# A change to a kernel

A Trainium2 kernel in Tile. Each change is traced through the code before it is run; then its result is given, and at the end why.

## The inputs

From the reference program:

~~~python
D_MODEL = 1024
BATCH = 1
SEQ = 256
DEPTH = 4
N_MIXERS = 3
RET_HEADS = 4
RET_DK = D_MODEL // RET_HEADS
RET_DV = 2 * RET_DK
RET_CHUNK = 128
GN_EPS = 1e-5
LRU_WIDTH = (5 * D_MODEL) // 4
LRU_BLOCKS = 10
LRU_BLOCK_DIM = LRU_WIDTH // LRU_BLOCKS
CONV_WIDTH = 4
LRU_C = 8.0
MLA_HEADS = 8
MLA_NOPE = 128
MLA_ROPE = 64
MLA_V = 128
MLA_Q_RANK = 384
MLA_KV_RANK = 256
ATTN_BLOCK = 128
D_FF = 4 * D_MODEL
ROPE_BASE = 10000.0
LN_EPS = 1e-5
RMS_EPS = 1e-6
ALPHA = (2.0 * DEPTH) ** 0.25
BETA = (8.0 * DEPTH) ** -0.25
N_RET = (DEPTH + 2) // 3
N_LRU = (DEPTH + 1) // 3
N_MLA = DEPTH // 3
DEPTH_2 = 1
GRID_W = 64
DILATED_GROUPS = ((128, 1), (512, 4), (2048, 16))
N_GROUPS_A = len(DILATED_GROUPS)
HEADS_PER_GROUP_A = 8
HEAD_DIM_A = 64
N_HEADS_A = N_GROUPS_A * HEADS_PER_GROUP_A
GROUP_WIDTH_A = HEADS_PER_GROUP_A * HEAD_DIM_A
A_QKV_WIDTH = 3 * N_HEADS_A * HEAD_DIM_A
BAND_BLK = 64
N_HEADS_B = 8
N_KV_B = 2
GQA_GROUP_B = N_HEADS_B // N_KV_B
HEAD_DIM_B = 128
def setup_inputs(seed=0):
    out = dict(first_inputs(seed))
    for name, value in second_inputs(seed + 1).items():
        if name != "x":
            out[name + "_2"] = value
    return out
def setup_inputs(seed=0):
    import zlib
    import numpy as np
    out = dict(_drawn_inputs(seed))
    spreads = {}
    factors = {'ret_gn_g': 8.0,
     'lru_conv_b': 8.0,
     'lru_b_a': 8.0,
     'lru_b_x': 8.0,
     'mla_q_norm': 8.0,
     'mla_kv_norm': 8.0,
     'mla_w_uq': 3.061,
     'mix_norm_2': 6.994,
     'b_gate_2': 8.0,
     'q_norm_2': 8.0,
     'k_norm_2': 8.0,
     'ffn2_norm_2': 2.87}
    for name, (base, spread) in spreads.items():
        noise = np.random.default_rng([zlib.crc32(name.encode()), seed]).standard_normal(out[name].shape)
        drawn = base * np.exp(spread * noise) if base else spread * noise
        out[name] = __import__('jax').numpy.asarray(drawn.astype(out[name].dtype))
    for name, factor in factors.items():
        out[name] = (out[name] * factor).astype(out[name].dtype)
    return out
~~~

## The kernel

This version passes the check below. Parts that the changes do not touch are left out, as marked.

~~~python
from contextlib import ExitStack
import numpy as np
import concourse.bass as bass
import concourse.tile as tile
from concourse import mybir
from concourse._compat import with_exitstack
F32 = mybir.dt.float32
F32R = mybir.dt.float32r
I32 = mybir.dt.int32
AF = mybir.ActivationFunctionType
ALU = mybir.AluOpType
AX = mybir.AxisListType
PSUM = bass.MemoryType.PSUM
DRAM = bass.MemoryType.DRAM
P = 128
S = 256
D = 1024
KD = D // P
# ... lines 19 to 27 left out
SPLIT_AHEAD = 5
# ... lines 29 to 85 left out
        for step, j in LRU_STEPS:
# ... lines 87 to 186 left out
def _consts():
# ... lines 188 to 213 left out
    for k, v in c.items():
        part = 2 if k.startswith("ax") else 1 if k in ("dec", "cmask") else 0
        off[k] = (part, sum(a.shape[1] for a in arrs[part]), v.shape[1])
        arrs[part].append(v.astype(np.float32))
    arr = [np.ascontiguousarray(np.concatenate(a, 1)) for a in arrs]
    hot = []
    for dil, odd in ((1, 0), (1, 1), (4, 0), (16, 0)):
# ... lines 221 to 224 left out
        hot.append(np.concatenate([oh.astype(np.float32),
# ... lines 226 to 230 left out
def kernel_body(ctx, tc, d, out, dbg=None):
    nc = tc.nc
    ctx.enter_context(tc.manual_schedule())
    nv, ns, ng, nt = nc.vector, nc.scalar, nc.gpsimd, nc.tensor
    const = ctx.enter_context(tc.tile_pool(name="const", bufs=1))
    rawp = ctx.enter_context(tc.tile_pool(name="rawp", bufs=RAW_BUFS))
# ... lines 237 to 240 left out
    sm = ctx.enter_context(tc.tile_pool(name="sm", bufs=4))
    accp = ctx.enter_context(tc.tile_pool(name="accp", bufs=1, space=PSUM))
    pp = ctx.enter_context(tc.tile_pool(name="pp", bufs=4, space=PSUM))
    drp = ctx.enter_context(tc.tile_pool(name="drp", bufs=1, space=DRAM))
    def stt(o, a, s, b, op0, op1):
        nv.scalar_tensor_tensor(out=o, in0=a, scalar=s, in1=b, op0=op0, op1=op1)
    def tt(o, a, b, op, eng=None):
        (eng or nv).tensor_tensor(out=o, in0=a, in1=b, op=op)
    def ts2(o, a, s1, s2, op0, op1):
        nv.tensor_scalar(out=o, in0=a, scalar1=s1, scalar2=s2, op0=op0, op1=op1)
    def ts1(o, a, s1, op0):
        nv.tensor_scalar(out=o, in0=a, scalar1=s1, scalar2=None, op0=op0)
    def act(o, i, f, **kw):
        ns.activation(out=o, in_=i, func=f, **kw)
    def mm(o, a, b, start, stop):
        nt.matmul(out=o, lhsT=a, rhs=b, start=start, stop=stop)
    MUL, ADD, SUB, MAX = ALU.mult, ALU.add, ALU.subtract, ALU.max
    def psb(name="pp"):
        return pp.tile([P, 512], F32, tag="pp", name=name)
    def split(src, h, l):
        ns.copy(out=h, in_=src)
        tt(l, src, h.bitcast(F32), SUB)
    seg_off = {}
    offs = []
    for e in STREAM:
# ... lines 266 to 272 stand in the diff
        n_split = min(n_split, st["base"] + HL_BUFS)
        while True:
            k = st["dma"]
            held = [st["split"]] + st["whole"] + [n for n, _ in st["late"] or ()]
            if k < n_dma and k - min(held) < RAW_BUFS:
                c = _width(STREAM[k])
                t = rawp.tile([P, CMAX], F32, tag="raw", name="raw")
# ... lines 280 to 294 left out
            if k in WHOLE:
                st["hl"][k] = t[:, :c]
                st["whole"].append(k)
# ... lines 298 to 300 left out
            ns.copy(out=hl[:, 0, :c], in_=t[:, :c])
            low = (hl[:, 1, :c], t[:, :c], hl[:, 0, :c].bitcast(F32), SUB)
            if st["late"] is None or k < st["soon"]:
                tt(*low)
            else:
# ... lines 306 to 311 stand in the diff
        if st["late"]:
            st["late"] = st["late"][n:]
    def low_parts(late, soon=0):
        st["soon"] = st["i"] + soon
        old, st["late"] = st["late"] or [], [] if late else None
        for k, low in old:
            if late and k >= st["soon"]:
                st["late"].append((k, low))
            else:
                tt(*low)
# ... lines 322 to 324 left out
            st["base"] = st["i"]
    def get(name):
        i = st["i"]
        e = STREAM[i]
        assert e[1] == name, (i, e, name)
# ... lines 330 to 335 stand in the diff
            return hl
        c, kk = _width(e), e[4]
        return [hl[:, n, :c].rearrange("p (k w) -> p k w", k=kk) for n in range(2)]
    def ws(ps, ch, xT, kk, c0=0, first=True, last=True):
        h, l = ch
        for k in range(kk):
            w = slice(c0, c0 + P)
            mm(ps, h[:, k, w], xT[:, k, 0, :], first and k == 0, False)
            mm(ps, h[:, k, w], xT[:, k, 1, :], False, False)
            mm(ps, l[:, k, w], xT[:, k, 0, :], False, last and k == kk - 1)
    def ws2(bank, ch, xT, kk, c0=0):
        h, l = ch
        w = slice(c0, c0 + P)
        for k in range(kk):
            mm(bank, h[:, k, w], xT[:, k], k == 0, False)
            mm(bank[:, :S], l[:, k, w], xT[:, k, 0, :], False, k == kk - 1)
    def ws2_sum(bank, o):
        nv.tensor_reduce(out=o, in_=bank.rearrange("p (a n) -> p n a", a=2), axis=AX.X, op=ADD)
    def xs(ps, ch, xT, t, k0, kk, first, last, w0=0, w=None):
# ... lines 355 to 361 left out
    def xs_front(items, xT, after=None):
        pin(True)
        low_parts(True)
        chs = [get(item[0]) for item in items]
        def part(t, c, passes):
            tok = slice(t * P, (t + 1) * P)
            _, k0, kk, outs, last = items[c]
# ... lines 369 to 373 left out
        for t in range(2):
            for c in range(len(chs)):
                part(t, c, ((0, 0), (1, 0)))
                if t == 0 and c >= len(chs) - 2:
                    yield
# ... lines 379 to 403 left out
    def down_tail(acc, get_item, n_items, perm=False):
# ... lines 405 to 407 left out
        for t in range(2):
            tok = slice(t, S, 2) if perm else slice(t * P, (t + 1) * P)
            for n in range(2):
                w = slice(n * 512, (n + 1) * 512)
                for j, (hid, (h, l)) in enumerate(items):
                    if t == 1 and n == 1 and j >= n_items - 2:
# ... lines 414 to 416 left out
                        yield acc[t]
# ... lines 418 to 421 left out
            yield acc[t]
        pin(False)
    def front(names, xT, banks, done, stops=(2, 4)):
        pin(True)
        low_parts(True)
        out = [(get(name), banks()) for name in names]
        for g in range(2):
            for n, (ch, ps) in enumerate(out):
                for k in range(4 * g, 4 * g + 4):
                    mm(ps[:, 0:S], ch[0][:, k], xT[:, k, :, 0:P], k == 0, False)
                if g == 1 and n in stops:
                    yield
        low_next(2)
        for ch, ps in out:
            for k in range(4):
                mm(ps[:, S:2 * S], ch[0][:, k], xT[:, k, :, P:S], False, False)
        for n, (ch, ps) in enumerate(out):
# ... lines 439 to 441 left out
            for k in range(KD):
                mm(v[:, :, 0], ch[1][:, k], xT[:, k, 0, :].rearrange("p (t n) -> p t n", t=2),
                   False, k == KD - 1)
            if n == len(out) - 3:
                low_parts(False)
            else:
                low_next(1)
            done(n, ps)
            st["base"] += 1
# ... lines 451 to 460 stand in the diff
            n[0] += 1
            if n[0] > 2:
                return psb("fr")
            tag = f"a0{n[0] - 1}"
# ... lines 465 to 486 left out
    nv.memset(mhalf, -0.5)
    def rsqrt(o, v, mul, add):
        n = v.shape[-1]
        e = sm.tile([P, 16], F32, tag="ve", name="ve")
        ts2(e[:, :n], v, mul, add, MUL, ADD)
        tt(o, e[:, :n], mhalf[:, :n], ALU.pow, ng)
    def to_xT(xT, y, t, halves=(0, 1)):
        for g in halves:
            if t == 0:
                ps = psb("trp")
# ... lines 497 to 503 left out
    def new_xT():
        return xtp.tile([P, KD, 2, S], F32R, tag="xT", name="xT")
# ... lines 506 to 510 left out
    def post_ln(x, acc_t, t, g, b):
        z = new_x(t)
        bs = sm.tile([P, 2, 6], F32, tag="bs", name="bs")
        for n, w in enumerate(halves):
            stt(z[:, w], x[:, w], ALPHA, acc_t[n], MUL, ADD)
            nv.bn_stats(out=bs[:, n], in_=z[:, w])
            if n == 0:
                yield
        mv = sm.tile([P, 2], F32, tag="mv", name="mv")
        nv.bn_aggr(out=mv, in_=bs)
        rs = sm.tile([P, 1], F32, tag="rs", name="rs")
        rsqrt(rs, mv[:, 1:2], 1.0, LN_EPS)
        for w in halves:
            stt(z[:, w], z[:, w], mv[:, 0:1], g[:, w], SUB, MUL)
            stt(z[:, w], z[:, w], rs, b[:, w], MUL, ADD)
        return z
    def residual(x, acc_t, t, c):
        z = new_x(t)
        for n, w in enumerate(halves):
            stt(z[:, w], acc_t[n], c, x[:, w], MUL, ADD)
            if n == 0:
                yield
        return z
    def rms_rows(x, g, t):
# ... lines 535 to 538 left out
        tt(ss[:, 0:1], ss[:, 0:1], ss[:, 1:2], ADD)
        rs = sm.tile([P, 1], F32, tag="rs", name="rs")
        rsqrt(rs, ss[:, 0:1], 1.0 / D, RMS_EPS)
        for w in halves:
            stt(o[:, w], x[:, w], rs, g[:, w], MUL, MUL)
# ... lines 544 to 554 left out
    trges = tabs.enter_context(ExitStack())
    trg = trges.enter_context(tc.tile_pool(name="trg", bufs=1, side="right"))
# ... lines 557 to 560 left out
    def positions():
        nc.gpsimd.dma_start(out=pi_, in_=d["positions"].partition_broadcast(P))
        nv.memset(rb[32:33], 1.0)
        nc.gpsimd.dma_start(out=hot, in_=d["hot"])
        nc.gpsimd.dma_start(out=rb[0:32], in_=d["rel_bias_2"])
    def angles(k):
        if k == "r":
            nv.tensor_copy(out=pf, in_=pi_)
        ang = trg.tile([P, S], F32, name="ang")
        ts1(ang, pf, C("inv" + k), MUL)
        both = []
        for f, sh in (("sin", 0.0), ("cos", 0.25)):
            n_ = trg.tile([P, S], F32, tag="n" + f, name="n" + f)
            r_ = trg.tile([P, S], F32, tag="r" + f, name="r" + f)
# ... lines 575 to 580 stand in the diff
                elif step == 1:
                    ts1(n_, n_, MAGIC, ADD)
                elif step == 2:
                    ts1(n_, n_, -MAGIC, ADD)
                elif step < 6:
                    stt(r_, n_, -(C1, C2, C3)[step - 3], ang if step == 3 else r_, MUL, ADD)
                elif step == 6:
                    ts2(r_, r_, float(np.pi / 2) * (sh > 0), PI, ADD, ALU.min)
                elif step == 7:
                    ts1(r_, r_, -PI, MAX)
                else:
                    act(o, r_, AF.Sin)
        if k == "m":
            ts1(sins, trig["sinm"], C("sgn"), MUL)
    def gate_tables():
        ab = trg.tile([P, 10], F32, name="ab")
        ex = trg.tile([P, 10], F32, name="ex")
        s_ = trg.tile([P, 10], F32, name="s_")
        q_ = trg.tile([P, 10], F32, name="q_")
        po = trg.tile([P, 10], F32, name="po")
        lam = V("lru_lam", 0, 10)
        ts1(ab, lam, -1.0, MUL)
        tt(ab, ab, lam, MAX)
        act(ex, ab, AF.Exp, scale=-1.0)
        ts1(s_, ex, 2.0, ADD)
        nv.reciprocal(out=s_, in_=s_)
        tt(s_, s_, ex, MUL)
        tt(q_, s_, s_, MUL)
        nv.memset(po, 1.0 / 17)
        for n in (15, 13, 11, 9, 7, 5, 3, 1):
            tt(po, po, q_, MUL)
            ts1(po, po, 1.0 / n, ADD)
        tt(po, po, s_, MUL)
        ts2(ab, lam, -1.0, 0.0, MUL, MAX)
        ts1(po, po, 4.0, MUL)
        stt(sp2, ab, 2.0, po, MUL, ADD)
        ts1(spn, sp2, -2.0, MUL)
        ts1(hb[:, 0], V("lru_b_a", 0, 10), 0.5, MUL)
        ts1(hb[:, 1], V("lru_b_x", 0, 10), 0.5, MUL)
# ... lines 620 to 633 stand in the diff
        with tc.tile_pool(name="mlpp", bufs=5) as mp:
            hid = {}
            def evac(j, src):
                r = mp.tile([P, 2, S], F32, tag="r", name="r", bufs=2)
                h = mp.tile([P, 2, 2, S], F32R, tag="h", name="h")
                act(r, src, AF.Relu)
                act(r, r, AF.Square)
                split(r, h[:, :, 0], h[:, :, 1])
                hid[j - 1], hid[j] = h[:, 0], h[:, 1]
            sums = {}
            def done(j, ps):
                if j % 2 == 0:
# ... lines 646 to 652 stand in the diff
                if hook:
                    hook(j)
                if j < nf:
                    ch = get("mlp_w1")
                    ps = psb()
                    ws2(ps, ch, xT, KD)
                    if j % 2 == 0:
# ... lines 660 to 666 stand in the diff
                    for t in range(2):
                        down(acc, t, hid[c], ch, c == 0, False, perm)
            yield from down_tail(acc, lambda j: (hid[nf - tail + j], get("mlp_w2")), tail, perm)
    def ret(j, xT):
        with tc.tile_pool(name="retp", bufs=2) as rp:
            hd = {}
            def rope(a, nm):
# ... lines 674 to 676 left out
                tt(b, a, sin[:, None, :].to_broadcast([P, 2, S]), MUL)
                tt(a, a, cos[:, None, :].to_broadcast([P, 2, S]), MUL)
                tt(o[:, 0], a[:, 0], b[:, 1], SUB)
                tt(o[:, 1], a[:, 1], b[:, 0], ADD)
                return o
            def qk(h, nm, mid=None):
                a = rp.tile([P, 512], F32, tag="ra", name="ra", bufs=1)
                a = a.rearrange("p (c n) -> p c n", c=2)
                for c in range(2):
                    ps = psb()
                    ws2(ps, get("ret_w_in"), xT, KD)
                    ws2_sum(ps, a[:, c])
# ... lines 689 to 691 left out
            def vg(h, nm, mid=None, ps=None, c0=0):
                ps = ps or [psb() for _ in range(2)]
                for c in range(c0, 4):
                    ch = get("ret_w_in")
# ... lines 696 to 700 left out
            def vg_out(h, nm, ps):
# ... lines 702 to 705 left out
                for t in range(2):
                    if nm == "v":
                        split(ps[t], o[:, t, 0], o[:, t, 1])
                    else:
                        act(o[:, t], ps[t], AF.Tanh, scale=0.5)
                        stt(o[:, t], o[:, t], 1.0, ps[t], ADD, MUL)
                hd[h, nm] = o
            def st_a(h):
                q, k = hd.pop((h, "q")), hd.pop((h, "k"))
                ps = psb()
# ... lines 716 to 720 left out
                tt(s_, ps[:, :384], C("dec", h * 384, 384), MUL)
# ... lines 722 to 724 left out
            def st_b(h):
# ... lines 726 to 728 left out
                for t in range(2):
                    ps = psb()
# ... lines 731 to 801 left out
    def lru(xT):
        with tc.tile_pool(name="lrup", bufs=2) as lp:
            rec, gate, uvs, yTs, half, parts, xcs = {}, {}, {}, {}, {}, {}, {}
            def conv(j, xc):
                wab = lp.tile([P, 2, 2, P], F32, tag="wab", name="wab")
                nc.gpsimd.dma_start(out=wab, in_=d["lru_wab"][j])
                uc = lp.tile([P, 2, S], F32, tag="uc", name="uc", bufs=3)
                for w in range(3, -1, -1):
                    for c in range(2):
                        b, n = 2 * j + c, 3 - w
                        cw, o = V("lru_conv_w", 10 * w + b), uc[:, c, n:]
                        if n == 0:
                            act(o, xc[:, c], AF.Identity, scale=cw, bias=V("lru_conv_b", b))
                        else:
                            stt(o, xc[:, c, :S - n], cw, o, MUL, ADD)
                uvs[j] = (wab, uc)
            def gelu_a(j, g):
                g2 = lp.tile([P, 2, S], F32, tag="g2", name="g2", bufs=3)
                act(g2, g, AF.Square, scale=float(np.sqrt(0.044715)))
                stt(g2, g2, 1.0, g, ADD, MUL)
                half[j] = g2, g
            def gelu_b(j):
                g2, g = half.pop(j)
                act(g2, g2, AF.Tanh, scale=float(np.sqrt(2 / np.pi)))
                stt(g2, g2, 1.0, g, ADD, MUL)
                gate[j] = g2
            def step_c(j):
                wab, uc = uvs.pop(j)
                th = lp.tile([P, 2, 2, S], F32, tag="th", name="th")
                for n in range(2):
                    pg = psb().rearrange("p (c n) -> p c n", c=2)
                    for c in range(2):
                        mm(pg[:, c], wab[:, c, n], uc[:, c], True, True)
                    for c in range(2):
                        b = 2 * j + c
                        act(th[:, n, c], pg[:, c], AF.Tanh, scale=0.5, bias=hb[:, n, b:b + 1])
                u = lp.tile([P, 2, S], F32, tag="u", name="u")
                e = lp.tile([P, 2, S], F32, tag="e", name="e")
                for c in range(2):
                    b = slice(2 * j + c, 2 * j + c + 1)
                    act(u[:, c], th[:, 0, c], AF.Tanh, scale=sp2[:, b], bias=sp2[:, b])
                    act(e[:, c], th[:, 0, c], AF.Exp, scale=spn[:, b], bias=spn[:, b])
                act(e, e, AF.Copy, scale=0.5, bias=0.5)
                parts[j] = [uc, th, u, e]
            def step_s(j):
                s_ = lp.tile([P, 2, S], F32, tag="s_", name="s_")
                act(s_, parts[j][2], AF.Sqrt)
                parts[j].append(s_)
            def step_d(j):
                uc, th, u, e, s_ = parts.pop(j)
                b_ = lp.tile([P, 2, S], F32, tag="b_", name="b_", bufs=1)
                stt(b_, th[:, 1], 1.0, uc, ADD, MUL)
                stt(u, u, 1.0, e, ADD, MUL)
                tt(b_, b_, s_, MUL)
                stt(e, u, 2.0, e, SUB, MUL)
                tt(b_, b_, e, MUL)
                ts2(e, e, -2.0, -1.0, MUL, ADD)
                hh = lp.tile([P, 2, S], F32, tag="hh", name="hh", bufs=3)
                for c in range(2):
                    nv.tensor_tensor_scan(out=hh[:, c], data0=e[:, c], data1=b_[:, c],
                                          initial=0.0, op0=MUL, op1=ADD)
                rec[j] = hh
            def finish(j):
                hh = rec.pop(j)
                stt(hh, hh, -0.5, gate.pop(j), MUL, MUL)
                if j in LRU_WHOLE:
                    yTs[j] = hh
                    return
# ... lines 870 to 876 stand in the diff
                    xcs[j // 2] = lp.tile([P, 2, S], F32, tag="xc", name="xc")
                front_sum(ps, gs[:, c] if j == 1 else xcs[j // 2][:, c])
                if c == j == 1:
                    gelu_a(0, gs)
            yield from front(["lru_w_in"] * 6, xT, front_banks(), done)
            acc = acc_new()
            for step, j in LRU_STEPS[3:-2]:
# ... lines 884 to 899 stand in the diff
                        ch = get("lru_w_o")
                        for t in range(2):
                            if j in LRU_WHOLE:
                                for n in range(2):
# ... lines 904 to 907 left out
                        st["whole"] = st["whole"][j in LRU_WHOLE:]
                elif step == "V":
                    conv(j, xcs.pop(j))
                else:
                    {"C": step_c, "S": step_s, "D": step_d, "F": finish, "g": gelu_b}[step](j)
            yield from down_tail(acc, lambda j: (yTs[3 + j // 2][:, j % 2], get("lru_w_o")), 4)
    def mla(xT):
        scale = 192.0 ** -0.5
        with tc.tile_pool(name="mlap", bufs=2) as ap:
            pcs = [[psb() for _ in range(2)] for _ in range(2)]
# ... lines 918 to 922 left out
            def chain(t):
# ... lines 924 to 931 left out
                nv.tensor_copy(out=a, in_=pe[:, None, :].to_broadcast([P, 2, 64]))
                b = cn[:, 6].rearrange("p (r n) -> p r n", r=2)
                nv.tensor_copy(out=b[:, :, 0:32], in_=pe[:, None, 32:64].to_broadcast([P, 2, 32]))
                nv.tensor_copy(out=b[:, :, 32:64], in_=pe[:, None, 0:32].to_broadcast([P, 2, 32]))
                ts1(ss[:, 0:1], ss[:, 0:1], 256.0 / 384.0, MUL)
                rsqrt(rs, ss, 1.0 / 256, RMS_EPS)
                for o, ps, n, g in ((cn[:, 4:6], pk[:, :256], 1, gr[:, 3:5]),
                                    (cn[:, 0:3], pq[:, :384], 0, gr[:, 0:3])):
                    stt(o.rearrange("p k n -> p (k n)"), ps, rs[:, n:n + 1],
                        g.rearrange("p k n -> p (k n)"), MUL, MUL)
                cns.append(cn)
            def after(t):
                chain(t)
                st["ahead"] = MLA_AHEAD[t]
                pump(st["i"])
            st["ahead"] = 0
            qs, ks = ([[(p[n][:, :w], 0, w)] for p in pcs] for n, w in ((0, 384), (1, 320)))
            yield from xs_front(
# ... lines 950 to 954 left out
            for t in range(2):
                tok = slice(t * P, (t + 1) * P)
                for cc, k in (((4, 5, 3, 6), 3), ((0, 1, 2), 0)):
                    ps = psb("trp")
# ... lines 959 to 1016 left out
            def st_s(h):
# ... lines 1018 to 1025 left out
                tt(s_, ps[:, :384], C("cmask"), ADD)
                mx = sm.tile([P, 2], F32, tag="mx", name="mx")
                nv.tensor_reduce(out=mx[:, 0:1], in_=s_[:, 0:P], axis=AX.X, op=MAX)
                nv.tensor_reduce(out=mx[:, 1:2], in_=s_[:, P:384], axis=AX.X, op=MAX)
                ts1(mx, mx, -scale, MUL)
                sums = sm.tile([P, 2], F32, tag="sums", name="sums")
                act(s_[:, 0:P], s_[:, 0:P], AF.Exp, scale=scale, bias=mx[:, 0:1],
                    accum_out=sums[:, 0:1])
                act(s_[:, P:384], s_[:, P:384], AF.Exp, scale=scale, bias=mx[:, 1:2],
                    accum_out=sums[:, 1:2])
                hd[h, "s"] = (s_, sums)
            def st_n(h):
                s_, sums = hd[h, "s"]
                nv.reciprocal(out=sums, in_=sums)
                ts1(s_[:, 0:P], s_[:, 0:P], sums[:, 0:1], MUL)
                ts1(s_[:, P:384], s_[:, P:384], sums[:, 1:2], MUL)
            def st_t(h):
                s_, _ = hd.pop((h, "s"))
                ps = psb("trp")
# ... lines 1045 to 1047 left out
                ns.copy(out=pT, in_=ps[:, :384])
                hd[h, "pT"] = pT
            def st_v(h):
                pT, v = hd.pop((h, "pT")), hd.pop((h, "v"))
                ps = psb()
# ... lines 1053 to 1057 left out
            for u, n in MLA_STEPS:
# ... lines 1059 to 1061 left out
                elif u == "o":
                    if not acc:
                        acc = acc_new()
                    ch = get("mla_w_o")
# ... lines 1066 to 1069 left out
            yield from down_tail(acc, lambda c: (oT[:, 4 + c], get("mla_w_o")), 4)
    def ffn(seg, xT):
# ... lines 1072 to 1075 left out
        with tc.tile_pool(name="ffnp", bufs=8) as mp:
            hid = {}
            def evac(j, a, b):
                r = mp.tile([P, S], F32, tag="r", name="r", bufs=2)
                h = mp.tile([P, 2, S], F32R, tag="h", name="h")
                act(r, a, AF.Tanh, scale=0.5)
                stt(r, r, 1.0, a, ADD, MUL)
                tt(r, r, b, MUL)
                split(r, h[:, 0], h[:, 1])
                hid[j] = h
            sums = {}
            def done(n, ps):
                if n % 2 == 0:
# ... lines 1089 to 1095 stand in the diff
            for j in range(FRONT // 2, nf + lag):
                if j < nf:
                    su = mp.tile([P, 2, S], F32, tag="su", name="su", bufs=2)
                    for n in range(2):
# ... lines 1100 to 1106 stand in the diff
                if c < nf - tail:
                    ch = get(w[2])
                    for t in range(2):
                        down(acc, t, hid[c], ch, c == 0, False)
            yield from down_tail(acc, lambda j: (hid[nf - tail + j], get(w[2])), tail)
    bd = drp.tile([4, 8, 256], F32, name="bd")
    def bias_vectors():
# ... lines 1114 to 1119 stand in the diff
                nc.gpsimd.dma_start(out=bd[n], in_=bv[:, n * 256:(n + 1) * 256])
    def mix(xT, bd):
        with ExitStack() as es:
            mp = es.enter_context(tc.tile_pool(name="mixp", bufs=1))
            oTB = mp.tile([P, 8, 2, S], F32R, name="oTB")
# ... lines 1125 to 1128 left out
            bp = bes.enter_context(tc.tile_pool(name="mixb", bufs=1, side="right"))
# ... lines 1130 to 1134 left out
            for n, nm in enumerate(("q_norm_2", "k_norm_2")):
# ... lines 1136 to 1139 left out
                tt(rt[:, n, 0], ca, gb[:, None, :].to_broadcast([P, 2, P]), MUL)
                for a in range(2):
                    tt(rt[:, n, 1, :, a::2], sa[:, :, a::2],
# ... lines 1143 to 1147 left out
            def nrope_in(pss, w):
                parts = []
                for ps in pss:
                    q = wp.tile([P, 512], F32, tag="bq", name="bq", bufs=4)
                    r = wp.tile([P, 512], F32, tag="pe", name="br", bufs=4)
                    ns.copy(out=q[:, :w], in_=ps[:, :w])
                    act(r[:, :w], ps[:, :w], AF.Square)
                    parts.append((q, r))
                return parts
            def nrope(parts, nh, n):
                w = nh * P
                rss = []
                for q, r in parts:
                    ss = sm.tile([P, 4], F32, tag="ss4", name="ss4")
                    rs = sm.tile([P, 4], F32, tag="rs4", name="rs4")
                    nv.tensor_reduce(out=ss[:, :nh], axis=AX.X, op=ADD,
                                     in_=r[:, :w].rearrange("p (h n) -> p h n", h=nh))
                    rsqrt(rs[:, :nh], ss[:, :nh], 1.0 / P, RMS_EPS)
                    rss.append(rs)
                for t, (q, r) in enumerate(parts):
                    qv, rv = (o[:, :w].rearrange("p (h n) -> p h n", h=nh) for o in (q, r))
                    tt(qv, qv, rss[t][:, :nh, None].to_broadcast([P, nh, P]), MUL)
                    for a in range(2):
                        tt(rv[:, :, a::2], qv[:, :, 1 - a::2],
                           rt[:, n, 1, t, None, a::2].to_broadcast([P, nh, 64]), MUL)
                    tt(qv, qv, rt[:, n, 0, t, None, :].to_broadcast([P, nh, P]), MUL)
                    tt(q[:, :w], q[:, :w], r[:, :w], ADD)
            def bproj(n, c, ps):
                ch = get("w_in_2")
                for t in range(2):
                    xs(ps[t], ch, xT, t, 2 * c, 2, c == 0, c == 3)
            def bproj_in(n, ps):
                if n == 2:
                    for t in range(2):
                        ns.copy(out=vB[:, t], in_=ps[t][:, 256:512])
                return nrope_in(ps, 512 if n < 2 else 256)
            def btr(n, t):
                nh = 4 if n < 2 else 2
                o = hd["bo", n][t][0]
                pt = psb("trp")
# ... lines 1188 to 1190 left out
                ns.copy(out=dst[:, :, t * P:(t + 1) * P],
# ... lines 1192 to 1197 left out
            def b_s(h):
# ... lines 1199 to 1203 left out
                nv.tensor_reduce(out=mx, in_=ps.rearrange("p (t n) -> p t n", t=2), axis=AX.X,
# ... lines 1205 to 1207 left out
                su = sm.tile([P, 2], F32, tag="sums", name="sums")
                for t in range(2):
                    w = slice(t * S, (t + 1) * S)
                    act(e[:, w], ps[:, w], AF.Exp, scale=scB, bias=mx[:, t:t + 1],
                        accum_out=su[:, t:t + 1])
                hd["e", "b", h] = (e, su)
            def b_n(h):
                e, su = hd["e", "b", h]
                nv.reciprocal(out=su, in_=su)
                for t in range(2):
                    w = slice(t * S, (t + 1) * S)
                    ts1(e[:, w], e[:, w], su[:, t:t + 1], MUL)
            def b_t(h):
                e, su = hd.pop(("e", "b", h))
# ... lines 1222 to 1227 left out
                ns.copy(out=pT, in_=pt)
# ... lines 1229 to 1243 left out
                    nc.gpsimd.dma_start(out=tb[:, :, n], in_=src)
                return (tb, wp.tile([P, 2, 3, S], F32, tag="aqk", name="aqk"),
                        wp.tile([P, 2, 384], F32, tag="av", name="av"))
            def aproj_qk(p, g, c):
                if (c, g) == (0, 0):
# ... lines 1249 to 1263 stand in the diff
                ps = hd["v"]
                ch = get("w_in_2")
                for t in range(2):
                    xs(ps[t][:, :384], ch, xT, t, 2 * c, 2, c == 0, c == 3)
                if c == 3:
                    for t in range(2):
                        ns.copy(out=hd["a", p][2][:, t], in_=ps[t][:, :384])
            order = {0: ((1, 0), (2, 0), (0, 0), (0, 1)), 1: ((0, 0), (1, 1), (2, 1), (0, 1))}
            def a_s(p, hh, t):
                tb, qk, v = hd["a", p]
# ... lines 1274 to 1276 left out
                for n, (g, kt) in enumerate(order[t]):
                    mm(ps[:, n * P:(n + 1) * P], qk[r, 0, g, tok],
                       qk[r, 1, g, kt * P:(kt + 1) * P], True, True)
                e = wp.tile([P, 512], F32, tag="pe", name="pe", bufs=4)
                tab = tb[:, hh].rearrange("p a n -> p (a n)")[:, (1 - t) * P:(5 - t) * P]
                tt(e, ps, tab, ADD)
                mx = sm.tile([P, 1], F32, tag="mx1", name="mx1")
                nv.tensor_reduce(out=mx, in_=e, axis=AX.X, op=MAX, negate=True)
                su = sm.tile([P, 1], F32, tag="sums1", name="sums1")
                act(e, e, AF.Exp, bias=mx, accum_out=su)
                hd["e", "a", p, hh, t] = (e, su)
            def a_n(*k):
                e, su = hd[("e", "a") + k]
                nv.reciprocal(out=su, in_=su)
                ts1(e, e, su, MUL)
            def a_t(*k):
                e, su = hd.pop(("e", "a") + k)
# ... lines 1294 to 1297 left out
                ns.copy(out=pT.rearrange("p (a n) -> p a n", a=4)[:, :, ::-1],
# ... lines 1299 to 1314 left out
            ps = {n: [psb() for _ in range(2)] for n in (0, 2)}
            yield from xs_front([("w_in_2", 2 * (n % 4), 2, [[(b, 0, 512)] for b in
# ... lines 1317 to 1319 left out
            th = m = None
            for u, *k in MIX_STEPS:
# ... lines 1322 to 1328 left out
                elif u == "j":
                    if n == 0:
                        ps[1] = [psb() for _ in range(2)]
                    bproj(1, n, ps[1])
                elif u == "I":
                    hd["in", n] = bproj_in(n, ps.pop(n))
                elif u == "R":
                    hd["bo", n] = hd.pop(("in", n))
                    nrope(hd["bo", n], 4 if n < 2 else 2, n // 2)
                elif u == "X":
                    for t in range(2):
                        btr(n, t)
                elif u in "qk":
                    aproj_qk(n, k[0], "qk".index(u))
                elif u == "v":
                    aproj_v(n, k[0])
                elif u == "g":
                    if th is None:
                        bes.close()
                        bp = bes.enter_context(tc.tile_pool(name="mixg", bufs=1, side="right"))
                        th = bp.tile([P, 16, S], F32, name="thg")
# ... lines 1350 to 1360 stand in the diff
                    if u == "B":
                        ws(ps["m", n][:, 1], get("w_branch_b_2"), oTB, 8)
                    else:
                        ws(ps["m", n][:, 0], get("w_branch_a_2"), oTA, 4)
                    if n not in hd:
                        hd[n] = u
                        continue
                    if m is None:
                        wes.close()
# ... lines 1370 to 1374 left out
                    stt(a, th[:, n], 1.0, pm[:, 0], ADD, MUL)
                    stt(b, th[:, 8 + n], 1.0, pm[:, 1], ADD, MUL)
                    tt(a, a, b, ADD)
                    split(a, m[:, n, 0], m[:, n, 1])
            acc = acc_new()
            for c in range(4):
                ch = get("w_out_2")
                for t in range(2):
                    down(acc, t, m[:, c], ch, c == 0, False)
            yield from down_tail(acc, lambda c: (m[:, 4 + c], get("w_out_2")), 4)
# ... lines 1385 to 1388 left out
    def boundary(prev, fin, nxt):
        def rest(f):
            while True:
                try:
                    next(f)
                except StopIteration as e:
                    return e.value
        f = fin(0, next(prev))
        next(f)
        low_next(1)
        y0 = rest(f)
        xT = new_xT()
        f = fin(1, next(prev))
        next(f)
        to_xT(xT, y0, 0, (0,))
        next(prev)
        to_xT(xT, y0, 0, (1,))
        next(prev)
        next(prev, None)
        g = nxt(xT)
        next(g)
        y1 = rest(f)
        to_xT(xT, y1, 1, (0,))
        next(g)
        to_xT(xT, y1, 1, (1,))
        return g
    def ln(i, n):
        g, b = rows("ln_g", (i, n), gbp, "gB"), rows("ln_b", (i, n), tabp, "bB")
        def fin(t, a):
            x[t] = yield from post_ln(x[t], a, t, g, b)
            return x[t]
        return fin
    def ln_rms(i, n, name):
        last = ln(i, n)
        g = rows(name, (0,), tabp, "gC")
        def fin(t, a):
            return rms_rows((yield from last(t, a)), g, t)
        return fin
    def rms(name, c):
        g = rows(name, (0,), gbp, "gB")
        def fin(t, a):
            x[t] = yield from residual(x[t], a, t, c)
# ... lines 1431 to 1433 left out
             lambda xT: mlp(2, xT), lambda xT: ret(1, xT), lambda xT: mlp(3, xT, True)]
    st["ahead"] = 1
    pump(0)
    st["ahead"] = SPLIT_AHEAD
# ... lines 1438 to 1444 stand in the diff
        tap("mf"[i % 2] + str(i // 2))
    xd = drp.tile([S, D], F32, name="xd")
    for t in range(2):
        nc.gpsimd.dma_start(out=xd[t * P:(t + 1) * P, :], in_=x[t])
# ... lines 1449 to 1453 left out
    tabs.close()
# ... lines 1455 to 1459 left out
    for t in range(2):
        a = next(g)
        y = new_x(t)
        ss = sm.tile([P, 2], F32, tag="ss", name="ss")
        for n, w in enumerate(halves):
            stt(x[t][:, w], a[n], 0.25, x[t][:, w], MUL, ADD)
            act(a[n], x[t][:, w], AF.Square, accum_out=ss[:, n:n + 1])
            tt(y[:, w], x[t][:, w], gf[:, w], MUL)
            if t == 1 and n == 0:
                next(g)
                next(g)
        tt(ss[:, 0:1], ss[:, 0:1], ss[:, 1:2], ADD)
# ... lines 1472 to 1474 left out
        act(y[:, halves[1]], y[:, halves[1]], AF.Copy, scale=rs)
        for w in halves:
            nc.sync.dma_start(out=out[t:S:2, w], in_=y[:, w])
    next(g, None)
# ... lines 1479 to 1482 left out
def pack(inputs):
    w = {s: [] for s in SEGS}
    src = {}
    for seg, name, layer, r0, kk, runs in STREAM:
# ... lines 1487 to 1493 left out
        w[seg].append(a.reshape(kk, P, -1).transpose(1, 0, 2).reshape(-1))
# ... lines 1495 to 1524 left out
~~~

## The check

Each version is built for the chip and then run in the instruction-level simulator with its race detector on. The run must end, and the outputs must be finite and agree with the reference within bounds. A version can fail by a data race, a semaphore race, a deadlock, NaN or inf, wrong values, a read of memory that it has not written, or a refusal by the build. The simulator fills memory that was never written with NaN and refuses most reads of bytes that still belong to an earlier tile. Tile gives a tile its slot at its first write; tiles of one tag take their slots in the order in which the code first writes them, while other ready work may be reordered; a deadlock over slots is found when the kernel is built. The race detector takes semaphore waits and drains, with what follows from them, as order. Queue order serves between TensorE's matmuls and transposes, except in the row-tile case below; on another engine it does not order a compute instruction's write after an earlier compute instruction's read, whatever the distance. It also counts as data races, when nothing orders them, two engines on one PSUM bank and 32-partition quadrant, reads included; two matmuls from different row tiles of one tiling mode into one bank and quadrant; and two Pool instructions in which different Q7 cores both read or both write the same 16 partitions, the cores being counted from each operand's start partition. A wait on an engine's compute instruction covers its earlier compute instructions. Most reads of SBUF or PSUM bytes last written under another tensor's name are refused, padding included.

## Change 1, to the kernel above

~~~diff
--- before.py
+++ after.py
@@ -266,7 +266,7 @@
         offs.append(seg_off.get(e[0], 0))
         seg_off[e[0]] = offs[-1] + P * _width(e)
     st = {"i": 0, "dma": 0, "split": 0, "base": 0, "pin": False, "raw": {}, "hl": {},
-          "late": None, "soon": 0, "whole": [], "ahead": SPLIT_AHEAD}
+          "late": None, "soon": 0, "whole": [], "ahead": SPLIT_AHEAD, "then": []}
     NS = len(STREAM)
     def pump(i):
         n_dma, n_split = min(i + DMA_AHEAD, NS), min(i + st["ahead"], NS)
@@ -306,6 +306,12 @@
                 st["late"].append((k, low))
             st["hl"][k] = hl
             st["split"] += 1
+    def then(f, *a):
+        st["then"].append((f, a))
+    def flush():
+        old, st["then"] = st["then"], []
+        for f, a in old:
+            f(*a)
     def low_next(n):
         for _, low in (st["late"] or ())[:n]:
             tt(*low)
@@ -330,6 +336,7 @@
         if not st["pin"]:
             st["base"] = i
         pump(i + 1)
+        flush()
         st["i"] += 1
         hl = st["hl"].pop(i)
         if i in WHOLE:
@@ -451,10 +458,8 @@
             pump(st["i"])
         pin(False)
     def front_sum(ps, o):
-        v = ps.rearrange("p (t a n) -> p t a n", t=2, a=2)
-        o = o.rearrange("p (t n) -> p t n", t=2)
-        ns.copy(out=o, in_=v[:, :, 1])
-        tt(o, v[:, :, 0], o, ADD)
+        nv.tensor_reduce(out=o.rearrange("p (t n) -> p t n", t=2),
+                         in_=ps.rearrange("p (t a n) -> p t n a", t=2, a=2), axis=AX.X, op=ADD)
     def front_banks():
         n = [0]
         def bank():
@@ -575,6 +580,7 @@
             trig[f + k] = tabp.tile([P, S], F32, name=f + k)
             both.append((n_, r_, sh, trig[f + k]))
         for step in range(9):
+            yield
             for n_, r_, sh, o in both:
                 if step == 0:
                     ts2(n_, ang, float(1 / (2 * np.pi)), sh, MUL, ADD)
@@ -620,14 +626,16 @@
     positions()
     xT0 = new_xT()
     to_xT(xT0, x[0], 0)
+    def tables():
+        yield from angles("m")
+        yield
+        gate_tables()
+        yield from bias_vectors()
+        trges.close()
+    early_steps = tables()
     def early(j):
-        if j == 10:
-            angles("m")
-        elif j == 14:
-            gate_tables()
-        elif j == 18:
-            bias_vectors()
-            trges.close()
+        if j >= 10:
+            next(early_steps, None)
     def mlp(i, xT, perm=False, hook=None):
         nf = DFF // P
         tail = TAIL["mlp", i]
@@ -646,7 +654,7 @@
                     sums[0] = mp.tile([P, 2, S], F32, tag="su", name="su", bufs=2)
                 front_sum(ps, sums[0][:, j % 2])
                 if j % 2 == 1:
-                    evac(j, sums[0])
+                    then(evac, j, sums[0])
             yield from front(["mlp_w1"] * FRONT, xT, front_banks(), done)
             acc = acc_new()
             for j in range(FRONT, nf + MLP_LAG):
@@ -660,7 +668,7 @@
                         su = mp.tile([P, 2, S], F32, tag="su", name="su", bufs=2)
                     ws2_sum(ps, su[:, j % 2])
                     if j % 2 == 1:
-                        evac(j, su)
+                        then(evac, j, su)
                 c = j - MLP_LAG
                 if 0 <= c < nf - tail:
                     ch = get("mlp_w2")
@@ -870,7 +878,7 @@
                 yT = lp.tile([P, 2, 2, S], F32R, tag="yT", name="yT", bufs=3)
                 split(hh, yT[:, :, 0], yT[:, :, 1])
                 yTs[j] = yT
-            gs = lp.tile([P, 2, S], F32, tag="gs", name="gs")
+            gs = lp.tile([P, 2, S], F32, tag="gs", name="gs", bufs=1)
             def done(n, ps):
                 j, c = n // 2, n % 2
                 if c == 0 and j != 1:
@@ -884,16 +892,13 @@
                 j = int(j)
                 pump(st["i"] + 2)
                 if step in "RG":
-                    tag = "gs" if step == "G" else "xc"
-                    su = lp.tile([P, 2, S], F32, tag=tag, name=tag)
+                    ps = psb().rearrange("p (c n) -> p c n", c=2)
                     for c in range(2):
-                        ps = psb()
-                        ws2(ps, get("lru_w_in"), xT, KD)
-                        ws2_sum(ps, su[:, c])
+                        ws(ps[:, c], get("lru_w_in"), xT, KD)
                     if step == "G":
-                        gelu_a(j, su)
+                        gelu_a(j, ps)
                     else:
-                        xcs[j] = su
+                        xcs[j] = ps
                 elif step == "W":
                     yT = yTs.pop(j)
                     for c in range(2):
@@ -1089,7 +1094,7 @@
                     sums[0] = mp.tile([P, 2, S], F32, tag="su", name="su", bufs=2)
                 front_sum(ps, sums[0][:, n % 2])
                 if n % 2 == 1:
-                    evac(n // 2, sums[0][:, 0], sums[0][:, 1])
+                    then(evac, n // 2, sums[0][:, 0], sums[0][:, 1])
             yield from front([w[k % 2] for k in range(FRONT)], xT, front_banks(), done,
                              (4, 5) if seg == 1 else (3, 4))
             acc = acc_new()
@@ -1100,7 +1105,7 @@
                         ps = psb()
                         ws2(ps, get(w[n]), xT, KD)
                         ws2_sum(ps, su[:, n])
-                    evac(j, su[:, 0], su[:, 1])
+                    then(evac, j, su[:, 0], su[:, 1])
                 c = j - lag
                 if c < 0:
                     continue
@@ -1114,6 +1119,7 @@
         with tc.tile_pool(name="bvp", bufs=1, side="right") as bp:
             bv = bp.tile([8, 1024], F32, name="bv")
             for n, g in enumerate((0, 0, 1, 2)):
+                yield
                 ps = psb()
                 mm(ps[:8, :256], rb[:, g * 8:g * 8 + 8], hot[:, n * 256:(n + 1) * 256], True, True)
                 ns.copy(out=bv[:, n * 256:(n + 1) * 256], in_=ps[:8, :256])
@@ -1249,15 +1255,12 @@
                     hd["a", p] = bias_rows(p)
                 qk = hd["a", p][1]
                 ps = psb()
-                ws2(ps, get("w_in_2"), xT, KD)
+                ws(ps[:, :S], get("w_in_2"), xT, KD)
                 if c == 0:
                     o = qk[:, c, g].rearrange("p (t n) -> p t n", t=2)[:, :, ::-1]
-                    v = ps.rearrange("p (a t n) -> p a t n", a=2, t=2)
-                    act(o, v[:, 1], AF.Copy, scale=0.125)
-                    stt(o, v[:, 0], 0.125, o, MUL, ADD)
+                    act(o, ps[:, :S].rearrange("p (t n) -> p t n", t=2), AF.Copy, scale=0.125)
                 else:
-                    ns.copy(out=qk[:, c, g], in_=ps[:, S:])
-                    tt(qk[:, c, g], ps[:, :S], qk[:, c, g], ADD)
+                    ns.copy(out=qk[:, c, g], in_=ps[:, :S])
             def aproj_v(p, c):
                 if c == 0:
                     hd["v"] = [psb() for _ in range(2)]
@@ -1350,11 +1353,12 @@
                         hbg = bp.tile([P, 16], F32, name="hbg")
                         ts1(hbg, V("b_gate_2", 0, 16), 0.5, MUL)
                     b = k[0]
-                    pg = psb()
-                    ws2(pg, get("w_in_2"), xT, KD)
-                    o = th[:, 8 * b + n]
-                    ws2_sum(pg, o)
-                    act(o, o, AF.Tanh, scale=0.5, bias=hbg[:, 8 * b + n:8 * b + n + 1])
+                    if b == 0:
+                        ps["g"] = psb().rearrange("p (c n) -> p c n", c=2)
+                    ws(ps["g"][:, b], get("w_in_2"), xT, KD)
+                    for c in range(2 * b):
+                        act(th[:, 8 * c + n], ps["g"][:, c], AF.Tanh, scale=0.5,
+                            bias=hbg[:, 8 * c + n:8 * c + n + 1])
                 else:
                     if ("m", n) not in ps:
                         ps["m", n] = psb().rearrange("p (c n) -> p c n", c=2)
@@ -1438,7 +1442,8 @@
     consts(tabp, 1, nc.sync)
     to_xT(xT0, x[1], 1)
     pump(0)
-    angles("r")
+    for _ in angles("r"):
+        pass
     g = order[0](xT0)
     for i in range(7):
         g = boundary(g, ln(i // 2, i % 2), order[i + 1])
~~~

### Trace

1. The hunks, in order.
- `st` gains the list "then".
- `then` and `flush` are added. `flush` empties the list and calls each entry.
- `get` calls `flush()` after `pump(i + 1)`.
- `front_sum` becomes one VectorE `tensor_reduce` over a PSUM bank, in place of a ScalarE copy plus a VectorE add.
- `angles` yields before each of its 9 steps. `tables` chains angles, gates and bias vectors, and `early` advances it once per hook with j >= 10.
- `mlp`: both `evac` calls become `then(evac, ...)`; tags su, r, h.
- `lru`: `gs` gets bufs=1. Steps R and G leave their result in one PSUM bank of tag pp.
- `ffn`: both `evac` calls become `then(evac, ...)`; tag su.
- `bias_vectors` yields in its loop of 4.
- `aproj_qk` uses `ws` and one ScalarE evacuation.
- The mix step "g" puts both branches into one bank, `ps["g"]`.
- `angles("r")` is drained by a loop.

2. `front_sum`. `ps.rearrange("p (t a n) -> p t n a", t=2, a=2)` is [128, 2, 128, 2], reduced over a into [128, 2, 128]. `front` writes `ps[:, 0:S]` from `xT[:, k, :, 0:P]`, which is (a, n) for t=0, so the layout matches. There is one PSUM input and an SBUF fp32 output, and every element of `o` is written. The arithmetic is the same sum. Closed.

3. `angles` and `tables`. Calls 1 to 9 stop at the nine yields. Call 10 runs step 8 and `sins`, then stops at the bare yield. Call 11 runs `gate_tables`, opens bvp and stops at n=0. Calls 12 to 14 stop at n=1..3. Call 15 finishes, closes bvp and then trg, last opened first on the right side. The calls start at j=10, so call 15 is j=24, and nf = 4096/128 = 32 lets the loop reach at least j=31. `for _ in angles("r"): pass` runs that table completely before `order[0]`. Closed by `range(FRONT, nf + MLP_LAG)`.

4. `aproj_qk`. `ws(ps[:, :S], ...)` starts its group at k=0 and stops at k=7, and columns 0 to 255 are all written. The evacuations read only `ps[:, :S]`, from ScalarE, which can read PSUM. The scale 0.125 and the reversed output view are kept. Closed.

5. Mix step "g". With b=0 the bank is taken and `[:, 0]` written; `range(0)` evacuates nothing. With b=1 `[:, 1]` is written and both halves go through Tanh. The second group's start clears the bank's written bits, but group 0 has already ended, and the Trainium skill (PSUM) says that only bits are cleared, not data. If all b=0 steps came before the b=1 steps, `ps["g"]` would be overwritten; MIX_STEPS is left out, so nothing is concluded from that.

6. `lru` R and G. `conv` reads `xc[:, c, :S - n]` as in0 of `stt`, with `o` in SBUF as in1, so there is one PSUM input. `gelu_a` and `gelu_b` read `g` as in1 with g2 in SBUF, also one. Two groups share the bank in sequence, as in step 5. A bank taken at G is held until `gelu_b`, and one taken at R until step V, in a tag of 4 slots that `step_c` also uses twice. Whether all four slots are held when another `psb` call needs one depends on LRU_STEPS, which is left out. `gs` is allocated once per layer, so bufs=1 suffices. Open only on unseen lines.

7. Is a deferred `evac` always executed before `hid` is read? In the `mlp` loop j odd queues it, and `get("mlp_w2")` comes before `down(acc, t, hid[c], ...)`, so the flush comes first. In `down_tail` the tuple reads `hid[...]` before its `get`. The last pair could matter only for a tail of one or two items with a short lag; TAIL and MLP_LAG are left out. In the `ffn` loop the su of iteration j+1 is first written after `get(w[0])`, which has flushed, so bufs=2 holds there.

8. Deferral inside `front`. `front` gets all its chunks in `out = [(get(name), banks()) for name in names]`, then runs `done(n, ps)` for every n. Is there a `get` between two `done` calls? The printed body has `low_parts`, `low_next`, `done`, `st["base"] += 1` and, after that, `pump(st["i"])`; `flush` stands only in `get`. The unprinted lines 439 to 441 come before the low-part matmuls of an item, where all chunks are already fetched. So every queued evac waits for the first `get` after `front`.

9. How many su tiles does that span? For `ffn`, stops are (4, 5) with seg 1, and `boundary` relies on both yields, so index 5 must exist and FRONT is at least 6. `front_banks` hands out two accumulator banks and then pp banks, of which there are 4, which again gives 6. Done calls n = 0..5:
- n=0, 1: su tile A is written by two reduces; n=1 queues evac(0, A).
- n=2, 3: su tile B is written; n=3 queues evac(1, B).
- n=4: `sums[0] = mp.tile(..., tag="su", name="su", bufs=2)` is tile C, and `front_sum` writes it.

C needs A's slot. A is released only when all its readers are done, and these are in evac(0), traced after n=5. Before the change `evac` ran at n=1, so A's readers preceded C's first write.

10. Is that a cycle? In `ffn`, A's readers are `act(r, a, AF.Tanh)` on ScalarE, then `stt(r, r, 1.0, a, ADD, MUL)` and `tt(r, r, b, MUL)` on VectorE. C's first write is a `tensor_reduce`, also on VectorE, and it stands earlier in the code. In code order VectorE waits at that reduce for A's release, and the release needs two VectorE instructions queued behind it. The wait is circular.

In `mlp` A's only reader is the ScalarE Relu. If each engine only keeps its own order, that Relu could run while VectorE waits; if slots are given in one global code order, it stops there too.

11. Could the builder move the evac instructions ahead of C's write? They are ready work: they need only A, a slot of r and a slot of h, and all exist. Ordinary scheduling could rescue the kernel. The body enters `tc.manual_schedule()`, and the construction of `low_next`, `pump` and `then` suggests that the written order is kept on an engine. Nothing printed states how strictly that mode holds the order, so the cycle is likely, not certain.

12. Weighing. Steps 2 to 4 close. Steps 5 to 7 leave only questions on omitted step lists, of which the held PSUM banks in `lru` would also end in a slot deadlock. The strongest finding is steps 8 to 10: three su tiles first written with two slots, while the readers of the first are traced after the third's write and sit partly on the same engine. The forecast is that the build reports a deadlock over the su slots. If ready work is reordered despite the manual schedule, the version passes.

Verdict before the run: it deadlocks (chance of passing: 36 in 100).

### Result

The version deadlocked.

~~~text
DeadlockException: Deadlock detected!
Tile su_11779 (needed by I-11780, InstTensorReduce from kernel.py::461) is waiting for a slot of tag 'su' (without tag= or offset=, a tile's tag is its name) of pool 'ffnp' (bufs=2); all of that tag's slots are held by su_11696, su_11737.
Tile pp_11867 (needed by I-11880, InstMatmult from kernel.py::256) is waiting for a slot of tag 'pp' (without tag= or offset=, a tile's tag is its name) of pool 'pp' (bufs=4); all of that tag's slots are held by fr_11567, fr_11568, pp_11799, pp_11843.
Tile raw_11898 (needed by I-11899, InstDMACopy from kernel.py::281) is waiting for a slot of tag 'raw' (without tag= or offset=, a tile's tag is its name) of pool 'rawp' (bufs=6); all of that tag's slots are held by raw_11739, raw_11760, raw_11762, raw_11800, raw_11844, raw_11868.
If the tiles on a line above must be live at the same time, raise bufs= for their tag or give some of them another tag.
  line 1526, in kernel: with tile.TileContext(nc) as tc:
~~~

## Trying a fix

Steps 8 to 10 found it: I-11780, the `front_sum` reduce at line 461, needs su_11779, while su_11696 and su_11737 hold both slots of `ffnp`. Their queued `evac` calls must be flushed inside `front`; `mlp` shares that loop, so one line there mends both.

~~~diff
--- before.py
+++ after.py
@@ -454,4 +454,5 @@
             else:
                 low_next(1)
+            flush()
             done(n, ps)
             st["base"] += 1
~~~

An `evac` queued by one `done` is now emitted before the next `done`, so the readers of the first su tile precede the third tile's first write, and two slots suffice for any FRONT. The last pair still waits for the next `get`, before another su write. No space is added. The remaining risk is a hidden PSUM slot deadlock around `ps["g"]` or the lru banks, whose step lists are left out; a pass is likelier than not. Chance of passing: 77 in 100.

The patched version passed the check.

The pass confirms the cause in `ffn` and shows no PSUM slot deadlock behind it; the patched version was not run on a chip. The patch cures the fault for the check. It gives up only the part of the deferral in `front` that reached past the next `done`. That it "mends both" is too much for `mlp`: the message names `ffnp` but not `mlpp`, and in the written order VectorE reached I-11780 only behind every reduce of the four `mlp` calls, so `mlp` had no such deadlock to mend.

## Why change 1 failed

A tile's slot is free only after its last reader, so a first write that needs the slot must not stand, in its engine's order, in front of a reader that frees it. Slots are given at first write, in code order within a tag, and here the `stt` and `tt` of the first deferred `evac` in `ffn` stand behind the third su tile's `tensor_reduce` on VectorE. Before the change `done` called `evac` directly, so each pair's readers preceded the next su tile's first write.

On a chip. The build stops while the instructions are being ordered, so no program exists and nothing reaches a chip.

The trace in hindsight. The forecast was right, and steps 8 to 10 decided it. Steps 5, 6 and 7 rested in part on left-out lists (MIX_STEPS, LRU_STEPS, TAIL). The patched version still has the shared `ps["g"]` bank and the held `lru` banks, so those doubts close for this check, as does step 7's doubt about the last pair. Step 11's doubt is settled too: reordering of ready work did not free the slot. Step 9's lower bound of six items was inferred, FRONT being left out; the third su tile agrees with it. Step 10 left `mlp` undecided, and the message names no tile of its pool `mlpp`.

To carry over. When a change defers the readers of a pooled tile to a queue, find every place where the queue is emptied and count how many tiles of that tag are first written between two such places, against its bufs. Where there are more, see whether a deferred reader waits, on its own engine or through another, behind the write that needs the slot.
